# A change to a kernel

A Trainium2 kernel in raw Bass. Each change is traced through the code before it is run; then its result is given, and at the end why.

## The inputs

From the reference program:

~~~python
D_MODEL = 1024
BATCH = 1
SEQ = 2048
DEPTH = 1
A_HEADS = 4
A_DK = 128
A_DV = 128
A_QK = A_HEADS * A_DK
A_WIDTH = A_HEADS * A_DV
CHUNK = 64
B_HEADS = 8
B_KV_HEADS = 2
B_HEAD_DIM = 64
B_GROUP = B_HEADS // B_KV_HEADS
B_WIDTH = B_HEADS * B_HEAD_DIM
B_KV = B_KV_HEADS * B_HEAD_DIM
WINDOW = 128
BLOCK = 128
MIX_WIDTH = A_WIDTH + B_WIDTH
D_FF = -(-8 * D_MODEL // (3 * 256)) * 256
EPS = 1e-6
IN_SIZES = (A_QK, A_QK, A_WIDTH, A_WIDTH, B_WIDTH, B_KV, B_KV)
IN_COLS = sum(IN_SIZES)
SPLITS = tuple(int(s) for s in np.cumsum(IN_SIZES)[:-1])
kernel_name = 'hymba_hgrn2_swa_sink_alibi_block'
_drawn_inputs = setup_inputs
def setup_inputs(seed: int = 0) -> dict:
    key = jax.random.key(seed)
    ks = jax.random.split(key, 13)
    f32 = jnp.float32
    nrm = lambda k, shape, scale: jax.random.normal(k, shape, f32) * scale
    return {
        'x': jax.random.normal(ks[0], (BATCH, SEQ, D_MODEL), f32),
        'ln1_g': 1.0 + nrm(ks[1], (DEPTH, D_MODEL), 0.02),
        'w_in': nrm(ks[2], (DEPTH, D_MODEL, IN_COLS), D_MODEL ** -0.5),
        'lb_logits': nrm(ks[3], (DEPTH + 1, A_QK), 0.1),
        'hgrn_norm_g': 1.0 + nrm(ks[4], (DEPTH, A_WIDTH), 0.02),
        'attn_sinks': nrm(ks[5], (DEPTH, B_HEADS), 0.5),
        'attn_norm_g': 1.0 + nrm(ks[6], (DEPTH, B_WIDTH), 0.02),
        'w_out': nrm(ks[7], (DEPTH, MIX_WIDTH, D_MODEL), MIX_WIDTH ** -0.5),
        'ln2_g': 1.0 + nrm(ks[8], (DEPTH, D_MODEL), 0.02),
        'w_gate': nrm(ks[9], (DEPTH, D_MODEL, D_FF), D_MODEL ** -0.5),
        'w_up': nrm(ks[10], (DEPTH, D_MODEL, D_FF), D_MODEL ** -0.5),
        'w_down': nrm(ks[11], (DEPTH, D_FF, D_MODEL), D_FF ** -0.5),
        'final_g': 1.0 + nrm(ks[12], (D_MODEL,), 0.02),
    }
def setup_inputs(seed=0):
    import zlib
    import numpy as np
    out = dict(_drawn_inputs(seed))
    spreads = {}
    factors = {'lb_logits': 8.0,
     'hgrn_norm_g': 8.0,
     'attn_sinks': 3.336,
     'attn_norm_g': 4.602,
     'ln2_g': 4.975,
     'final_g': 2.888}
    for name, (base, spread) in spreads.items():
        noise = np.random.default_rng([zlib.crc32(name.encode()), seed]).standard_normal(out[name].shape)
        drawn = base * np.exp(spread * noise) if base else spread * noise
        out[name] = __import__('jax').numpy.asarray(drawn.astype(out[name].dtype))
    for name, factor in factors.items():
        out[name] = (out[name] * factor).astype(out[name].dtype)
    return out
~~~

## The kernel

This version passes the check below. Parts that the changes do not touch are left out, as marked.

~~~python
from contextlib import ExitStack
import concourse.bass as bass
from concourse import mybir
F32 = mybir.dt.float32
F32R = mybir.dt.float32r
I32 = mybir.dt.int32
ALU = mybir.AluOpType
ACT = mybir.ActivationFunctionType
AX_X = mybir.AxisListType.X
P = 128
T = 512
TB = T // P
CHUNK = 64
NCH = T // CHUNK
HEADS = 4
KV = 2
PAIRS = 4
BLOCK = 128
EPS = 1e-6
MASKED = -1e30
STEPS = PAIRS * TB
IN_GROUPS = 22
K_SLOT, V_SLOT = 0, 2
Q_SLOT = (1, 3, 8, 13)
F_SLOT = (4, 9, 14, 18)
SPLIT = 7
OUT_A = 22
A_UNITS = 4
A_KS = ((0, 1), (2, 4), (5, 6), (3, 7))
A_PLAN = {22: (0, 1), 23: (2,), 24: (4, 5), 25: (6,), 26: (7, 3)}
A_LAST = (1, 4, 6, 3)
XT_SLOT = 19
SLOTS = 27
SCORE, PROBS, P_TURN, PV = 2, 3, 4, 5
BV_TURN = 3
SWA_SUM, SWA_MUL = 21, 22
KEY_PRODUCTS, V_TURN, KEYS, UPDATE, OUTPUT, NORM_SUM, NORM_MUL = 2, 3, 3, 4, 5, 6, 7
PREP_PART = 3
FINAL_SUM, FINAL_TURN = 0, 2
def unit_made_at(slot):
    return {23: None, 24: 25, 25: 26, 26: None}.get(slot, slot + 2)
def column_of(slot):
    if slot == K_SLOT:
        return 2560
    if slot == V_SLOT:
        return 2688
    if slot in Q_SLOT:
        return 2048 + P * Q_SLOT.index(slot)
    a, part = head_part(slot)
    return (512, 0, 1024, 1536)[part] + P * a
def head_part(slot):
    for a, first in enumerate(F_SLOT):
        if 0 <= slot - first < 4:
            return a, slot - first
    return None, None
def head_at(slot, offset):
    return F_SLOT.index(slot - offset) if slot - offset in F_SLOT else None
def step_at(slot, first):
    return slot - first if 0 <= slot - first < STEPS else None
def is_first(n):
    return isinstance(n, int) and n == 0
def block_program(nc, x, ln1_g, w_in, lb_logits, hgrn_norm_g, attn_sinks, attn_norm_g, w_out, ln2_g,
                  w_gate, w_up, w_down, final_g, out):
    S, D = x.shape[1], x.shape[2]
    FF = w_gate.shape[2]
    NSB = S // T
    KD = D // P
    KF = FF // P
    CS = D // P
    assert S % T == 0 and KD == 8 and KF % 2 == 0 and TB == CS // 2
    DOWN_PARTS = [min(8, KF - k) for k in range(0, KF, 8)]
    ND = len(DOWN_PARTS)
    OUT_B = OUT_A + A_UNITS
    FFN0 = OUT_B + CS - 4
    DOWN0 = FFN0 + 2 * KF
    UNITS = DOWN0 + CS * ND
    assert DOWN_PARTS[1] == 8
    assert UNITS % 2 == 0 and DOWN0 % 2 == 0 and FFN0 % 2 == 0 and (2 * ND) % 2 == 0
    UH = UNITS // 2
    GROUPS = DOWN0
    DPARTS = CS * ND
    x_t = x.rearrange("o (n p) d -> (o n) p d", p=P)
    x_half = x.rearrange("o (n p) (h d) -> (o n) h p d", p=P, h=2)
    out_t = out.rearrange("o (n p) d -> (o n) p d", p=P)
    w_in_k = w_in.rearrange("o (k p) n -> (o p) k n", p=P)
    w_out_k = w_out.rearrange("o (k p) n -> (o p) k n", p=P)
    w_gate_k = w_gate.rearrange("o (k p) n -> (o p) k n", p=P)
    w_up_k = w_up.rearrange("o (k p) n -> (o p) k n", p=P)
    w_down_k = w_down.rearrange("o (k p) n -> (o p) k n", p=P)
    with ExitStack() as ctx:
        def sb(name, shape, dt=F32):
            return ctx.enter_context(nc.sbuf_tensor(name, shape, dt))
        def sem(name):
            return ctx.enter_context(nc.semaphore(name))
        def sems(name, n):
            return [sem(f"{name}{i}") for i in range(n)]
        h = sb("h", [P, KD, T])
        uhi = sb("uhi", [P, KD, T], F32R)
        ulo = sb("ulo", [P, KD, T], F32R)
        raw = [sb(f"raw{i}", [P, 8, P]) for i in range(2)]
        whi = [sb(f"whi{i}", [P, 8, P], F32R) for i in range(2)]
        wlo = [sb(f"wlo{i}", [P, 8, P], F32R) for i in range(2)]
        xs = [sb(f"xs{i}", [P, D]) for i in range(2)]
        os_ = [sb(f"os{i}", [P, D]) for i in range(2)]
        keyz = sb("keyz", [P, KV, 2, T + BLOCK])
        vals = sb("vals", [P, TB + 1, KV * 64])
        kstz = sb("kstz", [P, TB, 2, P])
        g1row = sb("g1row", [P, D])
        state = sb("state", [P, HEADS, P])
        gu = [sb(f"gu{i}", [P, T]) for i in range(2)]
        dist = sb("dist", [P, 2 * BLOCK])
        dist0 = sb("dist0", [P, 2 * BLOCK])
        ident = sb("ident", [P, P])
        ones = sb("ones", [P, P])
        causal = sb("causal", [P, P])
        g2 = sb("g2", [P, KD]); gf = sb("gf", [P, KD])
        ga = sb("ga", [P, HEADS]); gb = sb("gb", [P, PAIRS])
        lbl = sb("lbl", [P, 2, HEADS]); lbs = sb("lbs", [P, 4, HEADS])
        f_mul = sb("f_mul", [P, HEADS]); f_add = sb("f_add", [P, HEADS])
        sinks = sb("sinks", [P, 8]); nsinks = sb("nsinks", [P, 8])
        epst = sb("epst", [P, 1])
        xss = sb("xss", [P, 1]); xnrm = sb("xnrm", [P, 1]); xrn = sb("xrn", [P, 1])
        nrm = sb("nrm", [P, TB]); rnrm = sb("rnrm", [P, TB])
        hnrm = sb("hnrm", [P, TB]); hrnrm = sb("hrnrm", [P, TB])
        snrm = sb("snrm", [P, TB]); srnrm = sb("srnrm", [P, TB])
        mx = sb("mx", [P, 2]); nm = sb("nm", [P, 2, 2]); nms = sb("nms", [P, 2])
        es = sb("es", [P, 2]); rs = sb("rs", [P, 2, 2]); den = sb("den", [P, 2]); rd = sb("rd", [P, 2])
        act_at = nc.sbuf_base
        act_at = (act_at + 31) // 32 * 32
        ctx.enter_context(nc.sbuf_tensor("arena", [P, 2 * KF, T], F32))
        ahi = nc.alloc_sbuf_tensor_at("ahi", [P, KF, T], F32R, offset=act_at)
        alo = nc.alloc_sbuf_tensor_at("alo", [P, KF, T], F32R, offset=act_at + KF * T * 4)
        yhi, ylo = ahi, alo
        free_tiles = [act_at + 4 * T * k for k in list(range(KD, KF)) + list(range(KF + KD, 2 * KF))]
        if len(free_tiles) < 28:
            extra = ctx.enter_context(nc.sbuf_tensor("extra", [P, 28 - len(free_tiles), T], F32))
            base = nc.sbuf_base - 4 * T * (28 - len(free_tiles))
            free_tiles += [base + 4 * T * k for k in range(28 - len(free_tiles))]
        def tile(name, shape=(P, T)):
            return nc.alloc_sbuf_tensor_at(name, list(shape), F32, offset=free_tiles.pop(0))
        forget, key, cuminv, gateq, ivT, iv, sqo = (
            tile(n) for n in ("forget", "key", "cuminv", "gateq", "ivT", "iv", "sqo"))
        kstate = forget
        amask = tile("amask", (P, TB, P))
# ... lines 145 to 160 left out
        M = [ctx.enter_context(nc.psum_tensor(f"M{i}", [P, T], F32)) for i in range(4)]
        X = [ctx.enter_context(nc.psum_tensor(f"X{i}", [P, T], F32)) for i in range(4)]
        LAST_BANKS = (X[2:4], M[2:4], M[0:2], X[0:2])
        s_par = sem("s_par")
        s_idn = sem("s_idn")
        s_ini = sem("s_ini")
        s_ini2 = sem("s_ini2")
        s_ini3 = sem("s_ini3")
# ... lines 169 to 238 left out
        s_ktr = sem("s_ktr")
        s_kz = sem("s_kz")
        s_a = sem("s_a")
        s_am = sem("s_am")
        s_upd = sem("s_upd")
        s_st = sem("s_st")
        s_scar = sem("s_scar")
        s_o = sem("s_o")
        s_sq = sem("s_sq")
        s_y1 = sem("s_y1")
        s_asum = sem("s_asum")
        s_aroot = sem("s_aroot")
        s_arr = sem("s_arr")
        s_amul = sem("s_amul")
        s_ya = sem("s_ya")
        s_yahi = sem("s_yahi")
        s_yalo = sem("s_yalo")
        s_h = sem("s_h")
        s_hsq = sem("s_hsq")
        s_hacc = sem("s_hacc")
        s_gate = sems("s_gate", 2)
        s_up = sems("s_up", 2)
        s_silu = sems("s_silu", 2)
        s_prod = sems("s_prod", 2)
        s_ahi = sems("s_ahi", 2)
        s_alo = sems("s_alo", 2)
        s_h2 = sems("s_h2", 2)
        s_h2sq = sems("s_h2sq", 2)
        s_h2acc = sems("s_h2acc", 2)
        s_fin = sems("s_fin", 2)
        s_ftr = sem("s_ftr")
        s_osa = sem("s_osa")
        s_osb = sem("s_osb")
        INI, DST = 10, 4
        block = ctx.enter_context(nc.Block())
        def wait_group_read(eng, it, slot):
            a, part = head_part(slot)
            if slot == K_SLOT:
                eng.wait_ge(s_k, it * 4 + 4)
            elif slot == V_SLOT:
                eng.wait_ge(s_bvT, it + 1)
            elif slot in Q_SLOT:
                eng.wait_ge(s_q, it * PAIRS + Q_SLOT.index(slot) + 1)
            else:
                eng.wait_ge((s_tf, s_qs, s_iv, s_gs)[part], it * HEADS + a + 1)
        def wait_unit_used(eng, it, n):
            eng.wait_ge(s_group, it * GROUPS + n - 1)
        def over_superblocks(eng, prologue, body):
            prologue()
            if NSB > 1:
                with eng.Fori(0, NSB - 1) as it:
                    body(it, False)
            body(NSB - 1, True)
        @block.sync
        def _(sp):
            sp.dma_start(g1row[:, :], ln1_g[0, :].partition_broadcast(P)).then_inc(s_g1, 16)
            def load(it, s, k, src, nb=8, dst=None):
                if not is_first(it * UH + k):
                    sp.wait_ge(s_lo[s], it * UH + k)
                sp.dma_start(raw[s][:, 0:nb, :] if dst is None else dst, src).then_inc(s_raw[s], 16)
            def load_x(it, b, dst, done):
                sp.dma_start(dst[:, :], x_t[bass.ds(it * TB + b, 1), :, :].rearrange("o p d -> (o p) d")
                             ).then_inc(done, 16)
            def load_half(it, half, b):
                if half:
                    sp.wait_ge(s_xtr, it * 2 * TB + b + 1)
                else:
                    sp.wait_ge(s_ptr0, it * 2 * TB + 2 * TB)
                sp.dma_start(xh[b], x_half[bass.ds(it * TB + b, 1), half:half + 1, :, :].rearrange("o h p d -> (o h p) d")
                             ).then_inc(s_xh[b], 16)
            def load_in(it, units):
                for n in units:
                    load(it, n % 2, n // 2, w_in_k[:, :, column_of(n):column_of(n) + P])
# ... lines 312 to 323 left out
            def prologue():
                load_in(0, (1,))
                for b in range(2, TB):
                    load_x(0, b, first_x[b], s_x0[b])
                load_in(0, range(2, SPLIT + 2))
            def body(it, final):
# ... lines 330 to 344 left out
                with sp.Fori(0, CS // 2) as cc:
# ... lines 346 to 349 left out
                    for m in range(2 * ND):
                        half, part = divmod(m, ND)
                        k0, nb = 8 * part, DOWN_PARTS[part]
                        load(it, m % 2, cc * ND + DOWN0 // 2 + m // 2,
# ... lines 354 to 358 left out
        def _(pe):
            mm, tr = nc.tensor.matmul, nc.tensor.transpose
            def product(bank, s, hi, lo, kb, first, last):
                mm(bank, whi[s][:, kb, :], hi, start=first, stop=False)
                mm(bank, whi[s][:, kb, :], lo, start=False, stop=False)
                return mm(bank, wlo[s][:, kb, :], hi, start=False, stop=last)
            def spread(bank, factors, done):
                for b in range(TB):
                    last = mm(bank[:, b * P:(b + 1) * P], factors[:, b:b + 1].broadcast_to([P, P]), ident[:, :],
                              start=True, stop=True)
                last.then_inc(done, 1)
            def sums_spread(bank, squares, done):
                mm(bank[:, :], ones[:, :], squares, start=True, stop=True).then_inc(done, 1)
            def sums(bank, squares, done):
                for b in range(TB):
                    last = mm(bank[:, b:b + 1], squares[:, b * P:(b + 1) * P], ones[:, 0:1], start=True, stop=True)
                last.then_inc(done, 1)
            def prep(it, b, tile=xs[1]):
                pe.wait_ge(s_xn, it * TB + b + 2)
                for half in range(2):
                    if not is_first(it * 2 * TB + 2 * b):
                        pe.wait_ge(s_xulo, it * 2 * TB + 2 * b - 1 + half)
                    for c in range(4):
                        k = 4 * half + c
                        last = tr(X[2 + half][:, c * P:(c + 1) * P], tile[:, k * P:(k + 1) * P], ident[:, :])
                    last.then_inc(s_ptr0, 1)
# ... lines 385 to 412 left out
            def v_values(it):
                pe.wait_ge(s_bvT, it + 1)
                if not is_first(it):
                    pe.wait_ge(s_rroot, it * 2)
                for b in range(TB):
                    last = tr(X[1][:, b * P:(b + 1) * P], ivT[:, b * P:(b + 1) * P], ident[:, :])
                last.then_inc(s_vtr, 1)
            def scores(it, i):
                p, b = divmod(i, TB)
                if i == 0:
                    pe.wait_ge(s_k, it * 4 + 4)
                if b == 0:
                    pe.wait_ge(s_q, it * PAIRS + p + 1)
                if i:
                    pe.wait_ge(s_bias, it * STEPS + i)
                for par in range(2):
                    last = mm(X[0][:, par * 2 * BLOCK:(par + 1) * 2 * BLOCK], qT[p][:, b * P:(b + 1) * P],
                              keyz[:, p // 2, par, b * P:b * P + 2 * BLOCK], start=True, stop=True)
                last.then_inc(s_score, 1)
            def p_turn(it, i):
                pe.wait_ge(s_prob, it * STEPS + i + 1)
                if i:
                    pe.wait_ge(s_pT, it * STEPS + i)
                else:
                    pe.wait_ge(s_vals, it + 1)
                for n in range(4):
                    last = tr(X[1][:, n * P:(n + 1) * P], pr[i % 2][:, n * P:(n + 1) * P], ident[:, :])
                last.then_inc(s_ptr, 1)
            def pv(it, i):
                p, b = divmod(i, TB)
                g = p // 2
                pe.wait_ge(s_pT, it * STEPS + i + 1)
                if b == 0 and p:
                    pe.wait_ge(s_oT, it * PAIRS + p)
                for par in range(2):
                    for kb in range(2):
                        last = mm(M[3][64 * par:64 * par + 64, b * P:(b + 1) * P],
                                  vals[:, b + kb, 64 * g:64 * g + 64],
                                  pT[i % 2][:, (2 * par + kb) * P:(2 * par + kb + 1) * P],
                                  start=(kb == 0), stop=(kb == 1))
                last.then_inc(s_pv, 1)
            def iv_turn(it, a):
                pe.wait_ge(s_iv, it * HEADS + a + 1)
                if a:
                    pe.wait_ge(s_ya, it * HEADS + a)
                else:
                    pe.wait_ge(s_osb, it * TB + 1)
                for b in range(TB):
                    last = tr(X[3][:, b * P:(b + 1) * P], ivT[:, b * P:(b + 1) * P], ident[:, :])
                last.then_inc(s_ivtr, 1)
            def keys(it, a):
                pe.wait_ge(s_key, it * HEADS + a + 1)
                pe.wait_ge(s_qdec, it * HEADS + a + 1)
                if a:
                    pe.wait_ge(s_y1, it * HEADS + a)
                else:
                    pe.wait_ge(s_osa, it * TB + 1)
                for b in range(TB):
                    last = mm(X[2][:, b * P:(b + 1) * P], key[:, b * P:(b + 1) * P],
                              qdec[a % 2][:, b * P:(b + 1) * P], start=True, stop=True)
                last.then_inc(s_a, 1)
            def key_turn(it, a):
                pe.wait_ge(s_kst, it * HEADS + a + 1)
                pe.wait_ge(s_ivt, it * HEADS + a + 1)
                for b in range(TB):
                    last = tr(X[3][:, b * P:(b + 1) * P], kstate[:, b * P:(b + 1) * P], ident[:, :])
                last.then_inc(s_ktr, 1)
            def update(it, a):
                pe.wait_ge(s_kz, it * 2 * HEADS + 2 * a + 2)
                pe.wait_ge(s_am, it * HEADS + a + 1)
                for half in range(2):
                    for n in range(4):
                        b, c = divmod(4 * half + n, 2)
                        last = mm(X[2 + half][:, n * P:(n + 1) * P], kstz[:, b, c, :], iv[:, b * P:(b + 1) * P],
                                  start=True, stop=True)
                    last.then_inc(s_upd, 1)
            def output(it, a):
                pe.wait_ge(s_st, it * NCH * HEADS + NCH * a + 4)
                for b in range(TB):
                    mm(X[2][:, b * P:(b + 1) * P], iv[:, b * P:(b + 1) * P], amask[:, b, :],
                       start=(b == 0), stop=False, skip_group_check=True)
                for n in range(NCH):
                    if n > 4:
                        pe.wait_ge(s_st, it * NCH * HEADS + NCH * a + n)
                    before = state[:, a, :] if n == 0 else st[(n - 1) // 4][:, (n - 1) % 4, :]
                    last = mm(X[2][:, n * CHUNK:(n + 1) * CHUNK], before,
                              qdec[a % 2][:, n * CHUNK:(n + 1) * CHUNK],
                              start=False, stop=(n == NCH - 1), skip_group_check=True)
                last.then_inc(s_o, 1)
            def head_sum(it, a):
                pe.wait_ge(s_sq, it * HEADS + a + 1)
                pe.wait_ge(s_st, it * NCH * HEADS + NCH * a + NCH)
                sums(X[3], sqo, s_asum)
            def head_mul(it, a):
                pe.wait_ge(s_arr, it * HEADS + a + 1)
                spread(X[3], hrnrm, s_amul)
            def x_turn(it, j):
                half, b = divmod(j, TB)
                pe.wait_ge(s_xh[b], it * 32 + 16 * half + 16)
                if j:
                    pe.wait_ge(s_xT, it * 2 * TB + j)
                else:
                    pe.wait_ge(s_bias, it * STEPS + STEPS)
                for c in range(4):
                    last = tr(X[0][:, c * P:(c + 1) * P], xh[b][:, c * P:(c + 1) * P], ident[:, :])
                last.then_inc(s_xtr, 1)
            def final_sum(it):
                for half in range(2):
                    pe.wait_ge(s_h2acc[half], it * (KD // 2) + KD // 2 + 1)
                sums(X[1], sacc, s_nsum)
            def final_turn(it, b, banks):
                for s in s_fin:
                    pe.wait_ge(s, it * (KD // 2) + KD // 2)
                for half, bank in enumerate(banks):
                    for c in range(4):
                        last = tr(bank[:, c * P:(c + 1) * P], h[:, 4 * half + c, b * P:(b + 1) * P],
                                  ident[:, :])
                    last.then_inc(s_ftr, 1)
# ... lines 531 to 574 left out
            def out_b(it):
                for c, bank in zip(range(4, CS), (1, 2, 3, 0)):
                    n = OUT_B + c - 4
                    if bank == 1:
                        pe.wait_ge(s_yb, it * PAIRS + PAIRS)
                    if bank == 0:
                        pe.wait_ge(s_xT, it * 2 * TB + 2 * TB)
                    pe.wait_ge(s_lo[n % 2], it * UH + n // 2 + 1)
                    for k in range(KD):
                        last = product(X[bank][:, :], n % 2, yhi[:, k, :], ylo[:, k, :], k, k == 0, k == KD - 1)
                    last.then_inc(s_group, 1)
            def ffn_group(it, jj, n):
                pe.wait_ge(s_lo[n % 2], it * UH + FFN0 // 2 + 2 * jj + n // 2 + 1)
                for k in range(KD):
                    if is_first(jj) and n == 0:
                        pe.wait_ge(s_ulo, it * KD + k + 1)
                    last = product(M[n][:, :], n % 2, uhi[:, k, :], ulo[:, k, :], k, k == 0, k == KD - 1)
                last.then_inc(s_group, 1)
# ... lines 593 to 629 left out
            def prologue():
                pe.wait_ge(s_idn, 3)
                for b in range(TB):
                    prep(0, b, first_x[b])
                pe.wait_ge(s_ini, INI)
                slots(0, 0, SPLIT)
            over_superblocks(pe, prologue, body)
        @block.scalar
        def _(act):
            A = nc.scalar.activation
# ... lines 640 to 642 left out
            def make_hi(it, s, k, nb=8):
                act.wait_ge(s_raw[s], it * (UH * 16) + k * 16 + 16)
                A(whi[s][:, 0:nb, :], raw[s][:, 0:nb, :], ACT.Copy).then_inc(s_hi[s], 1)
            def prep(it, b, src=xs[0], dump=xdump):
                if is_first(it):
                    act.wait_ge(s_x0[b], 16)
                else:
                    act.wait_ge(s_x, (it - 1) * (TB * 16) + b * 16 + 16)
                if not is_first(it * TB + b):
                    act.wait_ge(s_xr, it * TB + b)
                A(dump[:, :], src[:, :], ACT.Square, accum_out=xss[:, :]).then_inc(s_xss, 1)
                act.wait_ge(s_xss, it * TB + b + 1)
                A(xnrm[:, :], xss[:, :], ACT.Sqrt, scale=1.0 / D, bias=epst[:, 0:1]).then_inc(s_xroot, 1)
            def first_hi(b):
                for half in range(2):
                    act.wait_ge(s_ptr0, 2 * b + half + 1)
                    A(uhi[:, 4 * half:4 * half + 4, b * P:(b + 1) * P],
                      X[2 + half][:, :].rearrange("p (c t) -> p c t", c=4), ACT.Copy).then_inc(s_xuhi, 1)
            def head_group(it, a, part, bank):
                if part == 0:
                    if a:
                        act.wait_ge(s_ktr, it * HEADS + a)
                    A(forget[:, :], bank, ACT.Tanh, scale=0.5).then_inc(s_tf, 1)
                if part == 1:
                    if a:
                        act.wait_ge(s_qdec, it * HEADS + a)
                    A(gateq[:, :], bank, ACT.Tanh, scale=0.5).then_inc(s_tq, 1)
                if part == 2:
                    if a:
                        act.wait_ge(s_ivtr, it * HEADS + a)
                    A(ivT[:, :], bank, ACT.Copy).then_inc(s_iv, 1)
                if part == 3:
                    if a >= 2:
                        act.wait_ge(s_yalo, it * HEADS + a - 1)
                    A(gate[a % 2][:, :], bank, ACT.Tanh, scale=0.5).then_inc(s_tg, 1)
            def iv_turn(it, a):
                act.wait_ge(s_ivtr, it * HEADS + a + 1)
                if a:
                    act.wait_ge(s_o, it * HEADS + a)
                A(iv[:, :], X[3][:, :], ACT.Copy).then_inc(s_ivt, 1)
            def key_turn(it, a):
                act.wait_ge(s_ktr, it * HEADS + a + 1)
                if a:
                    act.wait_ge(s_upd, it * 2 * HEADS + 2 * a)
                for c in range(2):
                    r = slice(64 * c, 64 * c + 64)
                    A(kstz[r, :, c, :], X[3][r, :].rearrange("p (b k) -> p b k", b=TB),
                      ACT.Copy).then_inc(s_kz, 1)
            def output(it, a):
                act.wait_ge(s_o, it * HEADS + a + 1)
                if a:
                    act.wait_ge(s_asum, it * HEADS + a)
                A(sqo[:, :], X[2][:, :], ACT.Square).then_inc(s_sq, 1)
            def head_sum(it, a):
                act.wait_ge(s_asum, it * HEADS + a + 1)
                if a:
                    act.wait_ge(s_arr, it * HEADS + a)
                A(hnrm[:, :], X[3][:, 0:TB], ACT.Sqrt, scale=1.0 / P, bias=epst[:, 0:1]).then_inc(s_aroot, 1)
            def head_mul(it, a):
                act.wait_ge(s_ya, it * HEADS + a + 1)
                A(yhi[:, a, :], gate[a % 2][:, :], ACT.Copy).then_inc(s_yahi, 1)
            def scores(it, i):
                w = i % 2
                act.wait_ge(s_nms, it * STEPS + i + 1)
                if i:
                    act.wait_ge(s_den, it * STEPS + i)
                for par in range(2):
                    half = pr[w][:, par * 256:(par + 1) * 256]
                    A(half, half, ACT.Exp, scale=0.125, bias=nm[:, w, par:par + 1],
                      accum_out=rs[:, w, par:par + 1])
                A(es[:, :], nms[:, :], ACT.Exp).then_inc(s_exp, 1)
            def p_turn(it, i):
                act.wait_ge(s_ptr, it * STEPS + i + 1)
                if i >= 2:
                    act.wait_ge(s_pv, it * STEPS + i - 1)
                A(pT[i % 2][:, :], X[1][:, :], ACT.Copy).then_inc(s_pT, 1)
            def pv(it, i):
                if i % TB == TB - 1:
                    p = i // TB
                    act.wait_ge(s_oT, it * PAIRS + p + 1)
                    A(qT[p][:, :], oT[p][:, :], ACT.Square).then_inc(s_osq, 1)
            def swa_hi(it, p):
                act.wait_ge(s_yb, it * PAIRS + p + 1)
                A(yhi[:, HEADS + p, :], oT[p][:, :], ACT.Copy).then_inc(s_ybhi, 1)
            def x_turn(it, j):
                half, b = divmod(j, TB)
                act.wait_ge(s_xtr, it * 2 * TB + j + 1)
                A(h[:, 4 * half:4 * half + 4, b * P:(b + 1) * P],
                  X[0][:, :].rearrange("p (c t) -> p c t", c=4), ACT.Copy).then_inc(s_xT, 1)
            def final_sum(it):
                act.wait_ge(s_nsum, it * 2 + 2)
                act.wait_ge(s_rroot, it * 2 + 1)
                A(nrm[:, :], X[1][:, 0:TB], ACT.Sqrt, scale=1.0 / D, bias=epst[:, 0:1]).then_inc(s_root, 1)
            def final_turn(it, b, banks):
                act.wait_ge(s_rroot, it * 2 + 2)
                act.wait_ge(s_ftr, it * 2 * TB + 2 * b + 1)
                act.wait_ge(s_out[b % 2], it * 32 + 16 * (b // 2) + 16)
                A(os_[b % 2][:, 0:D // 2], banks[0][:, :], ACT.Copy, scale=rnrm[:, b:b + 1]).then_inc(s_osa, 1)
            def store(it, b):
                act.wait_ge(s_osa, it * TB + b + 2)
                act.wait_ge(s_osb, it * TB + b + 2)
                act.dma_start(out_t[bass.ds(it * TB + b, 1), :, :].rearrange("o p d -> (o p) d"),
                              os_[b % 2][:, :]).then_inc(s_out[b % 2], 16)
            def slots(it, first, end, former=None):
                for slot in range(first, end):
# ... lines 748 to 757 left out
                    if slot == V_SLOT:
                        A(ivT[:, :], bank, ACT.Copy).then_inc(s_bvT, 1)
                    if slot == BV_TURN:
                        act.wait_ge(s_vtr, it + 1)
                        act.wait_ge(s_vcar, it + 1)
                        A(vals[:, 1:TB + 1, :], X[1][:, :].rearrange("p (b k) -> p b k", b=TB),
                          ACT.Copy).then_inc(s_vals, 1)
                    if slot in Q_SLOT:
                        A(qT[Q_SLOT.index(slot)][:, :], bank, ACT.Copy).then_inc(s_q, 1)
                    a, part = head_part(slot)
                    if a is not None:
# ... lines 769 to 797 left out
            def out_b(it):
                wait_unit_used(act, it, OUT_B + 1)
                make_hi(it, (OUT_B + 1) % 2, (OUT_B + 1) // 2)
                for c in range(CS):
# ... lines 802 to 805 left out
                    act.wait_ge(s_h, it * KD + c + 1)
                    A(uhi[:, c, :], h[:, c, :], ACT.Copy, scale=g2[:, c:c + 1]).then_inc(s_uhi, 1)
                    if c >= 2:
                        act.wait_ge(s_hacc, it * KD + c - 1)
                    A(sqs[c % 2][:, :], h[:, c, :], ACT.Square).then_inc(s_hsq, 1)
            def ffn_hi(it, jj, m):
                act.wait_ge(s_group, it * GROUPS + FFN0 + 4 * jj + m + 1)
                make_hi(it, m % 2, 2 * jj + (FFN0 + 2 + m) // 2)
            def silu(it, jj, j):
                act.wait_ge(s_gate[j], it * (KF // 2) + jj + 1)
                A(gu[j][:, :], gu[j][:, :], ACT.Silu).then_inc(s_silu[j], 1)
            def down_his(it, cc, units):
                for m in units:
                    act.wait_ge(s_dpart, it * DPARTS + cc * (2 * ND) + m - 1)
                    make_hi(it, m % 2, cc * ND + DOWN0 // 2 + m // 2, DOWN_PARTS[m % ND])
# ... lines 821 to 856 left out
            def prologue():
# ... lines 858 to 865 left out
                first_hi(TB - 1)
                act.wait_ge(s_ini, INI)
                act.wait_ge(s_ini2, 3)
                A(lbs[:, 0:2, :], lbs[:, 2:4, :], ACT.Exp).then_inc(s_ini3, 1)
# ... lines 870 to 872 left out
        def _(dve):
            V = nc.vector
# ... lines 875 to 895 left out
            def make_lo(it, s, k, nb=8):
                dve.wait_ge(s_hi[s], it * UH + k + 1)
                V.tensor_tensor(wlo[s][:, 0:nb, :], raw[s][:, 0:nb, :], whi[s][:, 0:nb, :].bitcast(F32),
                                ALU.subtract).then_inc(s_lo[s], 1)
            def prep(it, b, src=xs[0], dst=xs[1]):
                dve.wait_ge(s_xroot, it * TB + b + 1)
                if not is_first(it * TB + b):
                    dve.wait_ge(s_xn, it * TB + b + 1)
                V.reciprocal(xrn[:, :], xnrm[:, :]).then_inc(s_xr, 1)
                dve.wait_ge(s_xr, it * TB + b + 1)
                V.scalar_tensor_tensor(out=dst[:, :], in0=src[:, :], scalar=xrn[:, 0:1], in1=g1row[:, :],
                                       op0=ALU.mult, op1=ALU.mult).then_inc(s_xn, 1)
            def prep_split(it, b):
                columns = bass.ds(b * P, P)
                for half in range(2):
                    n = it * 2 * TB + 2 * b + half + 1
                    uh, ul = (u[:, 4 * half:4 * half + 4, columns] for u in (uhi, ulo))
                    xT = X[2 + half][:, :].rearrange("p (c t) -> p c t", c=4)
                    dve.wait_ge(s_ptr0, n)
                    if not is_first(it):
                        V.tensor_scalar(uh, xT, 1.0, None, ALU.mult).then_inc(s_xuhi, 1)
                    dve.wait_ge(s_xuhi, n)
                    V.tensor_tensor(ul, xT, uh.bitcast(F32), ALU.subtract).then_inc(s_xulo, 1)
            def denominators(it, i):
                w = i % 2
                dve.wait_ge(s_exp, it * STEPS + i + 1)
                V.tensor_tensor(den[:, :], rs[:, w, :], es[:, :], ALU.add).then_inc(s_den, 1)
                dve.wait_ge(s_den, it * STEPS + i + 1)
                if i:
                    dve.wait_ge(s_prob, it * STEPS + i)
                V.reciprocal(rd[:, :], den[:, :]).then_inc(s_rd, 1)
            def scores(it, i):
                p, b = divmod(i, TB)
                w = i % 2
                dve.wait_ge(s_score, it * STEPS + i + 1)
# ... lines 931 to 935 left out
                for par in range(2):
                    slope = 2.0 ** -(2 * p + par + 1)
                    half = slice(par * 256, (par + 1) * 256)
                    last = V.scalar_tensor_tensor(out=pr[w][:, half], in0=d[:, :], scalar=8.0 * slope,
                                                  in1=X[0][:, half], op0=ALU.mult, op1=ALU.add)
# ... lines 941 to 950 left out
            def head_group(it, a, part, bank):
                n = it * HEADS + a
                w = a % 2
                if part == 0:
# ... lines 955 to 958 left out
                    if a >= 2:
                        dve.wait_ge(s_kst, n - 1)
                    for c in range(NCH):
                        r = slice(c * CHUNK, (c + 1) * CHUNK)
                        last = V.tensor_tensor_scan(cum[w][:, r], forget[:, r], ones[:, 0:CHUNK], 1.0, ALU.mult, ALU.mult)
                    last.then_inc(s_cum, 1)
                if part == 1:
                    dve.wait_ge(s_tq, n + 1)
                    V.scalar_tensor_tensor(out=gateq[:, :], in0=gateq[:, :], scalar=1.0, in1=bank,
                                           op0=ALU.add, op1=ALU.mult).then_inc(s_qs, 1)
                    dve.wait_ge(s_qs, n + 1)
                    if a >= 2:
                        dve.wait_ge(s_o, n - 1)
                    V.scalar_tensor_tensor(out=qdec[w][:, :], in0=gateq[:, :], scalar=0.5, in1=cum[w][:, :],
                                           op0=ALU.mult, op1=ALU.mult).then_inc(s_qdec, 1)
                if part in (1, 2):
                    half = slice((part - 1) * (T // 2), part * (T // 2))
                    dve.wait_ge(s_cum, n + 1)
                    if a:
                        dve.wait_ge(s_key, n)
                    V.reciprocal(cuminv[:, half], cum[w][:, half]).then_inc(s_inv, 1)
                if part == 3:
                    dve.wait_ge(s_tg, n + 1)
                    V.scalar_tensor_tensor(out=gate[w][:, :], in0=gate[w][:, :], scalar=1.0, in1=bank,
                                           op0=ALU.add, op1=ALU.mult).then_inc(s_gs, 1)
            def keys(it, a):
                n = it * HEADS + a
                dve.wait_ge(s_a, n + 1)
                if a:
                    dve.wait_ge(s_o, n)
                V.tensor_tensor(amask[:, :, :].bitcast(I32),
                                X[2][:, :].rearrange("p (b c) -> p b c", b=TB).bitcast(I32),
                                causal[:, :].bitcast(I32).rearrange("p (o c) -> p o c", o=1)
                                .broadcast_to([P, TB, P]), ALU.bitwise_and).then_inc(s_am, 1)
            def update(it, a):
                n = it * HEADS + a
                s0 = it * (NCH * HEADS) + NCH * a
                if a:
                    dve.wait_ge(s_scar, n)
                    dve.wait_ge(s_o, n)
                for c in range(NCH):
                    if c % 4 == 0:
                        dve.wait_ge(s_upd, it * 2 * HEADS + 2 * a + c // 4 + 1)
                    before = state[:, a, :] if c == 0 else st[(c - 1) // 4][:, (c - 1) % 4, :]
                    if c:
                        dve.wait_ge(s_st, s0 + c)
                    last_token = (c + 1) * CHUNK - 1
                    V.scalar_tensor_tensor(out=st[c // 4][:, c % 4, :], in0=before,
                                           scalar=cum[a % 2][:, last_token:last_token + 1],
                                           in1=X[2 + c // 4][:, (c % 4) * P:(c % 4 + 1) * P],
                                           op0=ALU.mult, op1=ALU.add).then_inc(s_st, 1)
            def output(it, a):
                n = it * HEADS + a
                dve.wait_ge(s_sq, n + 1)
                dve.wait_ge(s_gs, n + 1)
                V.scalar_tensor_tensor(out=gate[a % 2][:, :], in0=X[2][:, :], scalar=ga[:, a:a + 1],
                                       in1=gate[a % 2][:, :], op0=ALU.mult, op1=ALU.mult).then_inc(s_y1, 1)
            def head_sum(it, a):
                n = it * HEADS + a
                dve.wait_ge(s_aroot, n + 1)
                if a:
                    dve.wait_ge(s_amul, n)
                V.reciprocal(hrnrm[:, :], hnrm[:, :]).then_inc(s_arr, 1)
            def head_mul(it, a):
                n = it * HEADS + a
                dve.wait_ge(s_amul, n + 1)
                dve.wait_ge(s_y1, n + 1)
                V.tensor_tensor(gate[a % 2][:, :], gate[a % 2][:, :], X[3][:, :], ALU.mult).then_inc(s_ya, 1)
            def head_lo(it, a):
                dve.wait_ge(s_yahi, it * HEADS + a + 1)
                V.tensor_tensor(ylo[:, a, :], gate[a % 2][:, :], yhi[:, a, :].bitcast(F32),
                                ALU.subtract).then_inc(s_yalo, 1)
            def swa_mul(it, p):
                dve.wait_ge(s_osq, it * PAIRS + p + 1)
                V.scalar_tensor_tensor(out=oT[p][:, :], in0=oT[p][:, :], scalar=gb[:, p:p + 1],
                                       in1=X[1][:, :], op0=ALU.mult, op1=ALU.mult).then_inc(s_yb, 1)
            def swa_lo(it, p):
                dve.wait_ge(s_ybhi, it * PAIRS + p + 1)
                V.tensor_tensor(ylo[:, HEADS + p, :], oT[p][:, :], yhi[:, HEADS + p, :].bitcast(F32),
                                ALU.subtract).then_inc(s_yblo, 1)
            def final_sum(it):
                dve.wait_ge(s_root, it * 2 + 2)
                V.reciprocal(rnrm[:, :], nrm[:, :]).then_inc(s_rroot, 1)
            def final_turn(it, b, banks):
                dve.wait_ge(s_rroot, it * 2 + 2)
                dve.wait_ge(s_ftr, it * 2 * TB + 2 * b + 2)
                dve.wait_ge(s_out[b % 2], it * 32 + 16 * (b // 2) + 16)
                V.tensor_scalar(os_[b % 2][:, D // 2:D], banks[1][:, :], rnrm[:, b:b + 1], None,
                                ALU.mult).then_inc(s_osb, 1)
# ... lines 1048 to 1116 left out
            def u_lo(it, c):
                dve.wait_ge(s_uhi, it * KD + c + 1)
                V.scalar_tensor_tensor(out=ulo[:, c, :], in0=h[:, c, :], scalar=g2[:, c:c + 1],
                                       in1=uhi[:, c, :].bitcast(F32), op0=ALU.mult,
                                       op1=ALU.subtract).then_inc(s_ulo, 1)
            def ffn_lo(it, jj, m):
                dve.wait_ge(s_group, it * GROUPS + FFN0 + 4 * jj + m + 1)
                make_lo(it, m % 2, 2 * jj + (FFN0 + 2 + m) // 2)
            def read_gate(it, jj, j):
                if not is_first(jj):
                    dve.wait_ge(s_alo[j], it * (KF // 2) + jj)
                V.tensor_tensor(gu[j][:, :], M[2 * j][:, :], factors, ALU.mult).then_inc(s_gate[j], 1)
# ... lines 1129 to 1141 left out
            def down_los(it, cc, units):
                for m in units:
                    dve.wait_ge(s_dpart, it * DPARTS + cc * (2 * ND) + m - 1)
                    make_lo(it, m % 2, cc * ND + DOWN0 // 2 + m // 2, DOWN_PARTS[m % ND])
                    if (m - 1) % ND == 0:
                        add_block(it, cc, (m - 1) // ND - 1)
# ... lines 1148 to 1192 left out
                    add_block(it, CS // 2 - 1, 1)
                    final_sum(it)
                    for b in range(TB):
                        final_turn(it, b, LAST_BANKS[b])
            def prologue():
                for b in range(TB):
                    prep(0, b, first_x[b], first_x[b])
                    if b:
                        prep_split(0, b - 1)
                    if b < 2:
                        make_lo(0, b, 0)
                prep_split(0, TB - 1)
                dve.wait_ge(s_ini, INI)
                dve.wait_ge(s_dst, DST)
                parameters()
                slots(0, 0, SPLIT)
            dve.wait_ge(s_g1, 16)
            over_superblocks(dve, prologue, body)
        @block.gpsimd
        def _(pool):
            G = nc.gpsimd
            for s in s_h2acc:
                pool.sem_inc(s, 1)
            G.memset(ident[:, :], 0.0).then_inc(s_idn, 1)
            G.memset(epst[:, :], EPS).then_inc(s_idn, 1)
            pool.wait_ge(s_idn, 2)
            G.affine_select(out=ident[:, :], in_=ident[:, :], compare_op=ALU.not_equal, fill=1.0, base=0,
                            pattern=[[-1, P]], channel_multiplier=1).then_inc(s_idn, 1)
            G.memset(ones[:, :], 1.0).then_inc(s_ini, 1)
            G.memset(keyz[:, :, :, :], 0.0).then_inc(s_ini, 1)
            G.memset(vals[:, :, :], 0.0).then_inc(s_ini, 1)
            G.memset(kstz[:, :, :, :], 0.0).then_inc(s_ini, 1)
            G.memset(state[:, :, :], 0.0).then_inc(s_ini, 1)
            G.memset(causal[:, :], -1.0).then_inc(s_ini, 1)
            G.iota(dist[:, :].bitcast(I32), [[1, 2 * BLOCK]], base=-BLOCK, channel_multiplier=-1).then_inc(s_ini, 1)
            pool.wait_ge(s_ini, 7)
            G.affine_select(out=causal[:, :], in_=causal[:, :], compare_op=ALU.is_ge, fill=0.0, base=0,
                            pattern=[[1, P]], channel_multiplier=-1).then_inc(s_ini, 1)
            G.tensor_copy(dist0[:, :], dist[:, :].bitcast(I32)).then_inc(s_ini, 1)
            pool.wait_ge(s_ini, 9)
            G.memset(causal[0:CHUNK, CHUNK:P], 0.0).then_inc(s_ini, 1)
            G.affine_select(out=dist0[:, :], in_=dist0[:, :], compare_op=ALU.is_ge, fill=MASKED, base=BLOCK,
                            pattern=[[-1, 2 * BLOCK]], channel_multiplier=1).then_inc(s_dst, 1)
            pool.wait_ge(s_dst, 1)
            G.affine_select(out=dist[:, :], in_=dist0[:, :], compare_op=ALU.is_ge, fill=MASKED, base=-1,
                            pattern=[[1, 2 * BLOCK]], channel_multiplier=-1).then_inc(s_dst, 1)
            pool.wait_ge(s_dst, 2)
            G.tensor_copy(dist0[:, BLOCK:2 * BLOCK], dist[:, BLOCK:2 * BLOCK]).then_inc(s_dst, 1)
            G.memset(dist0[:, 0:BLOCK], MASKED).then_inc(s_dst, 1)
            pool.wait_ge(s_dst, 4)
            pool.wait_ge(s_ini, 10)
            def copy(out, in_):
                return G.tensor_tensor(out, in_, ones[:, 0:1].broadcast_to(list(in_.shape)), ALU.mult)
            keys_all = keyz[:, :, :, :].rearrange("p g r t -> p (g r) t")
            def key_steps(it, a):
                n = it * HEADS + a
                pool.wait_ge(s_f, n + 1)
                if a:
                    pool.wait_ge(s_a, n)
                G.tensor_tensor(key[:, :], ones[:, 0:1].broadcast_to([P, T]), forget[:, :],
                                ALU.subtract).then_inc(s_key0, 1)
                pool.wait_ge(s_key0, n + 1)
                pool.wait_ge(s_inv, 2 * n + 2)
                G.tensor_tensor(key[:, :], key[:, :], cuminv[:, :], ALU.mult).then_inc(s_key, 1)
                pool.wait_ge(s_key, n + 1)
                ends = cum[a % 2][:, :].rearrange("p (c t) -> p c t", c=NCH)[:, :, CHUNK - 1:CHUNK]
                G.tensor_tensor(kstate[:, :].rearrange("p (c t) -> p c t", c=NCH),
                                key[:, :].rearrange("p (c t) -> p c t", c=NCH),
                                ends.broadcast_to([P, NCH, CHUNK]), ALU.mult).then_inc(s_kst, 1)
            def normalise(it, i):
                pool.wait_ge(s_rd, it * STEPS + i + 1)
                halves = pr[i % 2][:, :].rearrange("p (h k) -> p h k", h=2)
                G.tensor_tensor(halves, halves, rd[:, :].rearrange("p (h o) -> p h o", o=1)
                                .broadcast_to([P, 2, 2 * BLOCK]), ALU.mult).then_inc(s_prob, 1)
                if i == (PAIRS - 1) * TB + 1:
                    pool.wait_ge(s_bias, it * STEPS + i)
                    copy(dist0[:, :], dist[:, :]).then_inc(s_dist, 1)
            def carry_state(it, a):
                n = it * HEADS + a
                pool.wait_ge(s_o, n + 1)
                pool.wait_ge(s_st, it * (NCH * HEADS) + NCH * (a + 1))
                copy(state[:, a, :], st[1][:, 3, :]).then_inc(s_scar, 1)
            def slots(it, first, end):
                for slot in range(first, end):
                    if slot == 0:
                        if not is_first(it):
                            pool.wait_ge(s_score, it * STEPS)
                        copy(keys_all[:, :, 0:BLOCK], keys_all[:, :, T:T + BLOCK]).then_inc(s_kcar, 1)
                        if not is_first(it):
                            pool.wait_ge(s_pv, it * STEPS)
                        copy(vals[:, 0, :], vals[:, TB, :]).then_inc(s_vcar, 1)
                    i = step_at(slot, PROBS)
# ... lines 1285 to 1291 left out
                    if i is not None and i % TB == TB - 1 and i >= TB:
                        p = i // TB
                        pool.wait_ge(s_osq, it * PAIRS + p + 1)
                        if p >= 2:
                            pool.wait_ge(s_oacc, it * (PAIRS - 1) + p - 1)
                        G.tensor_tensor(qT[0][:, :], qT[0][:, :], qT[p][:, :], ALU.add).then_inc(s_oacc, 1)
            acc = sacc[:, 0:T]
            def body(it, final):
                slots(it, SPLIT, SLOTS)
                for c in range(KD):
                    pool.wait_ge(s_hsq, it * KD + c + 1)
                    if c == 0:
                        pool.wait_ge(s_out[0], it * 32 + 16)
                        copy(acc, sqs[0][:, :]).then_inc(s_hacc, 1)
                    else:
                        pool.wait_ge(s_hacc, it * KD + c)
                        G.tensor_tensor(acc, acc, sqs[c % 2][:, :], ALU.add).then_inc(s_hacc, 1)
                for c in range(KD):
                    pool.wait_ge(s_h2sq[c % 2], it * (KD // 2) + c // 2 + 1)
                    if c == 0:
                        pool.wait_ge(s_nsum, it * 2 + 1)
                        copy(acc, sqs[0][:, :]).then_inc(s_h2acc[0], 1)
                    else:
                        pool.wait_ge(s_h2acc[(c - 1) % 2], it * (KD // 2) + (c - 1) // 2 + 2)
                        G.tensor_tensor(acc, acc, sqs[c % 2][:, :], ALU.add).then_inc(s_h2acc[c % 2], 1)
                if not final:
                    slots(it + 1, 0, SPLIT)
            over_superblocks(pool, lambda: slots(0, 0, SPLIT), body)
_INS = ['x', 'ln1_g', 'w_in', 'lb_logits', 'hgrn_norm_g', 'attn_sinks', 'attn_norm_g', 'w_out', 'ln2_g', 'w_gate',
        'w_up', 'w_down', 'final_g']
def kernel(**inputs):
# ... lines 1323 to 1328 left out
    for name in _INS:
        a = _np.ascontiguousarray(inputs[name])
        arrays[f"in_{name}_dram"] = a
        args.append(nc.dram_tensor(f"in_{name}_dram", a.shape, _mybir.dt.from_np(a.dtype), kind="ExternalInput").ap())
    shape = inputs["x"].shape
    args.append(nc.dram_tensor("out_0_dram", shape, _mybir.dt.float32, kind="ExternalOutput").ap())
# ... lines 1335 to 1338 left out
~~~

## The check

Each version is built for the chip and then run in the instruction-level simulator with its race detector on. The run must end, and the outputs must be finite and agree with the reference within bounds. A version can fail by a data race, a semaphore race, a deadlock, NaN or inf, wrong values, a read of memory that it has not written, or a refusal by the build. The simulator fills memory that was never written with NaN and refuses most reads of bytes that still belong to an earlier tile.

## Change 1, to the kernel above

~~~diff
--- before.py
+++ after.py
@@ -104,7 +104,7 @@
         os_ = [sb(f"os{i}", [P, D]) for i in range(2)]
         keyz = sb("keyz", [P, KV, 2, T + BLOCK])
         vals = sb("vals", [P, TB + 1, KV * 64])
-        kstz = sb("kstz", [P, TB, 2, P])
+        kst = sb("kst", [P, TB, P])
         g1row = sb("g1row", [P, D])
         state = sb("state", [P, HEADS, P])
         gu = [sb(f"gu{i}", [P, T]) for i in range(2)]
@@ -269,7 +269,7 @@
         s_ftr = sem("s_ftr")
         s_osa = sem("s_osa")
         s_osb = sem("s_osb")
-        INI, DST = 10, 4
+        INI, DST = 9, 4
         block = ctx.enter_context(nc.Block())
         def wait_group_read(eng, it, slot):
             a, part = head_part(slot)
@@ -478,14 +478,14 @@
                     last = tr(X[3][:, b * P:(b + 1) * P], kstate[:, b * P:(b + 1) * P], ident[:, :])
                 last.then_inc(s_ktr, 1)
             def update(it, a):
-                pe.wait_ge(s_kz, it * 2 * HEADS + 2 * a + 2)
+                pe.wait_ge(s_kz, it * HEADS + a + 1)
                 pe.wait_ge(s_am, it * HEADS + a + 1)
-                for half in range(2):
-                    for n in range(4):
-                        b, c = divmod(4 * half + n, 2)
-                        last = mm(X[2 + half][:, n * P:(n + 1) * P], kstz[:, b, c, :], iv[:, b * P:(b + 1) * P],
+                for b in range(TB):
+                    for c in range(2):
+                        rows = slice(CHUNK * c, CHUNK * c + CHUNK)
+                        last = mm(X[2 + c][:, b * P:(b + 1) * P], kst[rows, b, :], iv[rows, b * P:(b + 1) * P],
                                   start=True, stop=True)
-                    last.then_inc(s_upd, 1)
+                last.then_inc(s_upd, 1)
             def output(it, a):
                 pe.wait_ge(s_st, it * NCH * HEADS + NCH * a + 4)
                 for b in range(TB):
@@ -683,11 +683,8 @@
             def key_turn(it, a):
                 act.wait_ge(s_ktr, it * HEADS + a + 1)
                 if a:
-                    act.wait_ge(s_upd, it * 2 * HEADS + 2 * a)
-                for c in range(2):
-                    r = slice(64 * c, 64 * c + 64)
-                    A(kstz[r, :, c, :], X[3][r, :].rearrange("p (b k) -> p b k", b=TB),
-                      ACT.Copy).then_inc(s_kz, 1)
+                    act.wait_ge(s_upd, it * HEADS + a)
+                A(kst[:, :, :], X[3][:, :].rearrange("p (b k) -> p b k", b=TB), ACT.Copy).then_inc(s_kz, 1)
             def output(it, a):
                 act.wait_ge(s_o, it * HEADS + a + 1)
                 if a:
@@ -996,16 +993,15 @@
                 if a:
                     dve.wait_ge(s_scar, n)
                     dve.wait_ge(s_o, n)
+                dve.wait_ge(s_upd, n + 1)
                 for c in range(NCH):
-                    if c % 4 == 0:
-                        dve.wait_ge(s_upd, it * 2 * HEADS + 2 * a + c // 4 + 1)
                     before = state[:, a, :] if c == 0 else st[(c - 1) // 4][:, (c - 1) % 4, :]
                     if c:
                         dve.wait_ge(s_st, s0 + c)
                     last_token = (c + 1) * CHUNK - 1
                     V.scalar_tensor_tensor(out=st[c // 4][:, c % 4, :], in0=before,
                                            scalar=cum[a % 2][:, last_token:last_token + 1],
-                                           in1=X[2 + c // 4][:, (c % 4) * P:(c % 4 + 1) * P],
+                                           in1=X[2 + c % 2][:, (c // 2) * P:(c // 2 + 1) * P],
                                            op0=ALU.mult, op1=ALU.add).then_inc(s_st, 1)
             def output(it, a):
                 n = it * HEADS + a
@@ -1221,15 +1217,14 @@
             G.memset(ones[:, :], 1.0).then_inc(s_ini, 1)
             G.memset(keyz[:, :, :, :], 0.0).then_inc(s_ini, 1)
             G.memset(vals[:, :, :], 0.0).then_inc(s_ini, 1)
-            G.memset(kstz[:, :, :, :], 0.0).then_inc(s_ini, 1)
             G.memset(state[:, :, :], 0.0).then_inc(s_ini, 1)
             G.memset(causal[:, :], -1.0).then_inc(s_ini, 1)
             G.iota(dist[:, :].bitcast(I32), [[1, 2 * BLOCK]], base=-BLOCK, channel_multiplier=-1).then_inc(s_ini, 1)
-            pool.wait_ge(s_ini, 7)
+            pool.wait_ge(s_ini, 6)
             G.affine_select(out=causal[:, :], in_=causal[:, :], compare_op=ALU.is_ge, fill=0.0, base=0,
                             pattern=[[1, P]], channel_multiplier=-1).then_inc(s_ini, 1)
             G.tensor_copy(dist0[:, :], dist[:, :].bitcast(I32)).then_inc(s_ini, 1)
-            pool.wait_ge(s_ini, 9)
+            pool.wait_ge(s_ini, 8)
             G.memset(causal[0:CHUNK, CHUNK:P], 0.0).then_inc(s_ini, 1)
             G.affine_select(out=dist0[:, :], in_=dist0[:, :], compare_op=ALU.is_ge, fill=MASKED, base=BLOCK,
                             pattern=[[-1, 2 * BLOCK]], channel_multiplier=1).then_inc(s_dst, 1)
@@ -1240,7 +1235,7 @@
             G.tensor_copy(dist0[:, BLOCK:2 * BLOCK], dist[:, BLOCK:2 * BLOCK]).then_inc(s_dst, 1)
             G.memset(dist0[:, 0:BLOCK], MASKED).then_inc(s_dst, 1)
             pool.wait_ge(s_dst, 4)
-            pool.wait_ge(s_ini, 10)
+            pool.wait_ge(s_ini, 9)
             def copy(out, in_):
                 return G.tensor_tensor(out, in_, ones[:, 0:1].broadcast_to(list(in_.shape)), ALU.mult)
             keys_all = keyz[:, :, :, :].rearrange("p g r t -> p (g r) t")
~~~

### Trace

1. The diff, hunk by hunk.
- Allocation: `kstz` [P, TB, 2, P] becomes `kst` [P, TB, P], halving 4 KiB to 2 KiB per partition.
- `INI` goes from 10 to 9.
- PE `update`: one wait `s_kz >= it*HEADS + a + 1`; eight matmuls of 64 contraction rows each; half c writes bank X[2 + c]; `s_upd` rises once per head.
- ACT `key_turn`: one full copy of X[3] into `kst`, with one `s_kz` increment; its `s_upd` wait is rescaled.
- DVE `update`: one `s_upd` wait before the loop; `in1` becomes `X[2 + c % 2][:, (c // 2) * P:...]`.
- GpSimd: one memset removed; `s_ini` waits 7, 9, 10 become 6, 8, 9.

2. Initialisation counts. The increments are now ones, keyz, vals, state, causal and iota, which is 6. The causal select and the `dist0` copy make 8, and `G.memset(causal[0:CHUNK, CHUNK:P], 0.0)` makes 9. PE, ACT and DVE wait through `INI`, which is 9. Each intermediate wait still covers every earlier increment, so no subset can meet it. Closed.

3. Is `kst` written before it is read? The zero fill was needed because `kstz` kept complementary rows zero. Now `A(kst[:, :, :], X[3][:, :].rearrange(...))` writes all 128 rows and all 4 blocks. PE waits for `s_kz >= it*4 + a + 1` before reading. Heads 0 to 3 give 1, 2, 3, 4, one increment each, on both sides. For the overwrite, ACT at a = 1 waits for `s_upd >= it*4 + 1`, which is on the last matmul of head 0. The Trainium skill states that matmuls start and complete in program order, so that increment covers the seven earlier reads. Closed.

4. Are the new matmul operands legal? For c = 1, `kst[64:128, b, :]` and `iv[64:128, b*P:(b+1)*P]` both start at partition 64 with 64 rows; the output is 128 partitions by 128 columns, 512 bytes of one bank. Both are fp32 in SBUF. The two row halves are different row tiles, and the PSUM page of the Trainium skill warns that different row tiles must not write one bank at the same time. Here c = 0 always targets X[2] and c = 1 always X[3], so neighbouring tiles of different row position never share a bank. The previous full-row work in X[2], `keys`, has been read by DVE before `s_am`; X[3], `key_turn`, has been read by ACT before `s_kz`. Both are awaited. Closed.

5. Does the DVE pick the right product? Product (b, c) is chunk 2b + c, in bank X[2 + c], columns block b. DVE chunk 0 reads X[2] block 0; chunk 1 reads X[3] block 0; chunk 4 reads X[2] block 2; chunk 7 reads X[3] block 3. These agree. The state chain through `before` and `st[c // 4]` is unchanged, and each link waits for `s_st >= s0 + c`. `s_upd >= n + 1` covers all eight products. The mapping closes on values.

6. Who overwrites X[2] and X[3] next? Previously X[2] held chunks 0 to 3 and X[3] held 4 to 7. Now X[2] holds chunks 0, 2, 4, 6. The next writer of X[2] is PE `output`, which the diff leaves alone:
`pe.wait_ge(s_st, it * NCH * HEADS + NCH * a + 4)`, followed by
`mm(X[2][:, b * P:(b + 1) * P], iv[...], amask[:, b, :], start=(b == 0), ...)` for b = 0 to 3.
At it = 0, a = 0 the threshold is 4. The fourth `s_st` increment is chunk 3's, so DVE has finished reading X[2] block 0 (chunk 0), X[3] block 0 (chunk 1), X[2] block 1 (chunk 2) and X[3] block 1 (chunk 3). X[2] blocks 2 and 3 have not been read. In the former layout the same value 4 meant that all of X[2] had been read.

7. Does another wait hold PE back? Inside `output`, the waits `s_st >= NCH*a + n` begin at n = 5, and they sit after all four `amask` matmuls and after the n = 0 to 4 state matmuls. So b = 2 writes X[2] columns 256:384 while DVE chunk 4 may be reading exactly those columns, and b = 3 writes 384:512 against chunk 6. Even b = 0 is in the same bank as the pending reads and sets `start=True`. For a = 2 the threshold is 20 at it = 0, while chunks 4 and 6 complete at 21 and 23; the gap repeats for every head.

8. Could work between `update` and `output` order them indirectly? They lie one slot apart (`UPDATE` 4, `OUTPUT` 5). PE `scores` waits for `s_bias`, a DVE increment of the preceding step, which might carry an order for heads 0 and 1, depending on the order inside the left-out `slots`. Score steps run at slots 2 to 17, since STEPS is 16. Head 2 outputs at slot 14 + 5 = 19 and head 3 at 18 + 5 = 23, past the last score. The remaining lines of `slots` are left out, so an accidental order there cannot be excluded, but nothing printed provides it. The staged waits at n = 5, 6, 7 show that `output` is written to run alongside the later DVE chunks.

9. X[3] in comparison. Its next writer, `head_sum`, waits for `s_st >= NCH*a + NCH`, all eight chunks. X[3] closes. `carry_state` also waits for all eight. On X[2], the later ACT `Square` and DVE `s_y1` reads follow `s_o`, so they add nothing to the conflict.

10. The consequence. PE writing and VectorE reading one bank in the same quadrants is the collision that the PSUM page of the Trainium skill reports as a hardware error, different columns included. Chunks 4 and 6 could also pick up output sums in place of key-value products, giving wrong values, but the detector sees the unordered access before the final comparison.

11. Weighing. Counts, operand partitions, bank choice and chunk mapping all close. The one open place is the unchanged `+ 4` in PE `output`, whose meaning depended on the old division of chunks between the banks. It no longer protects chunks 4 and 6 in X[2]. The forecast is a data race on X[2] between PE `output` and DVE `update`; wrong values rank behind it.

Verdict before the run: it fails with a data race (chance of passing: 5 in 100).

### Result

The version failed with a data race.

~~~text
PsumBankConflict: PSUM bank conflict (core 0): PE WRITE(X2) and the earlier DVE READ(X2) both use PSUM bank 6, partitions 0-31, and nothing orders them: the earlier instruction is DVE instruction #112 and engine PE is only synchronized with DVE instructions through #109.
Prior Instruction I-6040 : DVE TensorScalarPtr wait:S[s_st]>=R[DVE_tmp_6037] out=[dt.float32@st1_78_set+256:[[512, 128], [1, 128]]] in=[dt.float32@st1_78_set+128:[[512, 128], [1, 128]], dt.float32@cum0_59_set+447:[[512, 128], [1, 1]], dt.float32@X2_set+384:[[512, 128], [1, 128]]] op0=AluOpType.mult reverse0=False op1=AluOpType.add reverse1=False apply_transpose=False is_tensor_scalar_addr=False is_scalar_tensor_tensor=True is_tensor_tensor_scan=False negate_second_output=False  update:S[s_st]++1
Current Instruction I-971 :  PE Matmult wait:S[s_st]>=R[PE_tmp_968] out=[dt.float32@X2_set:[[512, 128], [1, 128]]] in=[dt.float32@amask_58_set:[[512, 128], [1, 128]], dt.float32@iv_56_set:[[512, 128], [1, 128]]] start_tensor_calc=True stop_tensor_calc=False tile_size=(128, 128) tile_position=(0, 0) 
~~~

## Trying a fix

Steps 6 and 7 found this. DVE #112 is chunk 6, which reads `X2_set+384` and writes `st1_78_set+256`; #109 is chunk 3, covered by `+ 4`. PE I-971 is `output` at b = 0. Chunk 6 is the last X[2] reader, so the entry threshold must be `+ 7`.

~~~diff
--- before.py
+++ after.py
@@ -488,5 +488,5 @@
                 last.then_inc(s_upd, 1)
             def output(it, a):
-                pe.wait_ge(s_st, it * NCH * HEADS + NCH * a + 4)
+                pe.wait_ge(s_st, it * NCH * HEADS + NCH * a + 7)
                 for b in range(TB):
                     mm(X[2][:, b * P:(b + 1) * P], iv[:, b * P:(b + 1) * P], amask[:, b, :],
~~~

With `+ 7`, chunks 0, 2, 4 and 6 have all read X[2] before its first overwrite; chunk 7 reads X[3] only. The waits for n = 5 to 7 are then already met and harmless. DVE `update` needs only the previous head's `s_o`, so no new cycle appears. No count or allocation changes. The remaining risk is a hidden fault in the row-sliced matmuls or a left-out use of a rescaled semaphore, which seems small. Chance of passing: 92 in 100.

The patched version passed the check.

The pass confirms that entry wait `+ 7` removes the reported race; the patched version was not run on a chip. It cures the fault while keeping `kst` and the changed bank mapping. It gives up the overlap of `output` with chunks 4 to 6, and the later waits for 5, 6 and 7 are now redundant. The forecast's "needs only" is false: `update` also waits for `s_scar` and `s_upd`.

## Why change 1 failed

The PE writes and the DVE reads of X[2] here use the same bank and all 128 partitions. The next PE write must therefore be ordered after the last of those reads, whichever columns are touched. The message and the page named in step 10 give that rule for a bank and its quadrants; the order comes from the code.

Before change 1, X[2] held chunks 0 to 3, so the value 4 covered the whole bank. Change 1 put chunks 4 and 6 there and left `+ 4` in place.

That page says such an overlap raises `PSUM_COLLISION` and spoils reads. Harm on a chip follows if they overlap (not run).

The trace in hindsight. Step 6 decided it, by finding that four `s_st` increments leave X[2] blocks 2 and 3 unread; step 7 holds too, with the later waits placed after the `amask` matmuls.

Recounted: thresholds 4 and 20, chunks 4 and 6 of head 2 at 21 and 23, output slots 19 and 23, `s_ini` at 6, 8 and 9.

Step 8 rested on the left-out `slots` lines; the message settles that no hidden order covered the reported pair. The pass of the patched version shows that the counts, the `kst` operands and the chunk mapping satisfy the check. Step 10's wrong values remain not run.

To carry over. When a change redistributes results between PSUM banks, recompute every semaphore threshold that guards the next write to each bank in the quadrants that are still to be read, including those in functions the diff leaves alone. Here the threshold must cover the last chunk read from X[2], not the first four chunks.
